# A change to a kernel

A Trainium2 kernel in raw Bass. Each change is traced through the code before it is run; then its result is given, and at the end why.

## The inputs

From the reference program:

~~~python
D_MODEL = 2048
BATCH = 1
SEQ = 256
DEPTH = 1
D_CONV = D_MODEL // 2
CONV_GROUPS = 16
CONV_WIDTH = 3
D_ATTN = D_MODEL - D_CONV
N_HEADS = 8
HEAD_DIM = D_ATTN // N_HEADS
D_MIX = D_CONV + D_ATTN
D_IN = 4 * D_CONV + 4 * D_ATTN
MOBA_BLOCK = 256
MOBA_TOPK = 3
Q_CHUNK = 64
EPS = 1e-6
CONV_WIDTH_2 = D_MODEL // 2
CONV_KERNEL = 31
SSM_WIDTH = D_MODEL // 2
SSM_GROUP = 16
SSM_GROUPS = SSM_WIDTH // SSM_GROUP
SSM_STATE = 64
N_BRANCHES = 2
IN_WIDTH = 2 * CONV_WIDTH_2 + SSM_WIDTH + N_BRANCHES * D_MODEL
PEER_HEADS = 8
PEER_KEYS = 128
PEER_EXPERTS = PEER_KEYS * PEER_KEYS
PEER_QDIM = 256
PEER_HALF = PEER_QDIM // 2
PEER_TOPK = 16
PEER_TOKEN_BLOCK = 128
RMS_EPS = 1e-6
LN_EPS = 1e-5
DT_MIN = 1e-3
DT_MAX = 1e-1
_drawn_inputs = setup_inputs
def setup_inputs(seed=0):
    out = dict(first_inputs(seed))
    for name, value in second_inputs(seed + 1).items():
        if name != "x":
            out[name + "_2"] = value
    return out
def setup_inputs(seed=0):
    import zlib
    import numpy as np
    out = dict(_drawn_inputs(seed))
    spreads = {}
    factors = {'norm_mix_2': 3.772,
     'b_gate_2': 26.162,
     'conv_b_dw_2': 13.373,
     'conv_ln_g_2': 13.105,
     'conv_ln_b_2': 24.348,
     'ssm_a_re_2': 64.0,
     'ssm_a_im_2': 19.653,
     'ssm_log_dt_2': 20.602,
     'ssm_b_re_2': 31.662,
     'ssm_b_im_2': 31.44,
     'ssm_c_re_2': 32.6,
     'ssm_c_im_2': 30.749,
     'norm_final_2': 20.167,
     'norm_ffn_2': 13.841}
    for name, (base, spread) in spreads.items():
        noise = np.random.default_rng([zlib.crc32(name.encode()), seed]).standard_normal(out[name].shape)
        drawn = base * np.exp(spread * noise) if base else spread * noise
        out[name] = __import__('jax').numpy.asarray(drawn.astype(out[name].dtype))
    for name, factor in factors.items():
        out[name] = (out[name] * factor).astype(out[name].dtype)
    return out
~~~

## The kernel

This version passes the check below. Parts that the changes do not touch are left out, as marked.

~~~python
from contextlib import ExitStack, contextmanager
import concourse.bass as bass
import concourse.mybir as mybir
F32 = mybir.dt.float32
F32R = mybir.dt.float32r
I32 = mybir.dt.int32
U32 = mybir.dt.uint32
ALU = mybir.AluOpType
ACT = mybir.ActivationFunctionType
AX_X = mybir.AxisListType.X
P = 128
T = 256
TT = T // P
D = 2048
KD = D // P
HALF = D // 2
KH = HALF // P
# ... lines 18 to 21 left out
GROUPS, STATE, GCH = 64, 64, 16
PAIRS = GROUPS // 2
HPAIRS = PAIRS // 2
CHUNK = 16
CHUNKS = T // CHUNK
TAPS2 = 31
PEER_H, PEER_K, KEYS = 8, 16, 128
# ... lines 29 to 43 left out
ROW = [row_of(s) for s in range(4 * PICKS)]
# ... lines 45 to 47 left out
SLAB = 2048
NSLAB = 4
NHIGH = 2
PSLOTS = 2
SQ = 4
# ... lines 53 to 82 stand in the diff
    def __init__(self, eng, sem):
        self.eng, self.sem, self.n, self.base = eng, sem, 0, 0
    def step(self, ins):
        ins.then_inc(self.sem, 1)
        self.n += 1
    def wait(self, but=0):
        self.eng.wait_ge(self.sem, self.base + (self.n - but))
    def do(self, ins):
        self.step(ins)
        self.wait()
    @contextmanager
    def loop(self, start, end, steps):
        before = self.n
        with self.eng.Fori(start, end) as i:
            self.base, self.n = i * steps + (before - start * steps), 0
            yield i
            assert self.n == steps, (self.n, steps)
        self.base, self.n = 0, before + (end - start) * steps
def build(nc, d):
    ctx = ExitStack()
    with ctx:
        def sb(name, shape, dt=F32):
            return ctx.enter_context(nc.sbuf_tensor(name, shape, dt))
        def sem(name):
            return ctx.enter_context(nc.semaphore(name))
        with nc.sbuf_tensor("weight_low", [P, NSLAB, SLAB], F32R) as w_low, \
                nc.sbuf_tensor("operand_low", [P, KD, T], F32R) as o_low, \
                nc.sbuf_tensor("operand_high", [P, KD, T], F32R) as o_high, \
                nc.sbuf_tensor("weight_high", [P, NHIGH, SLAB], F32R) as w_high:
# ... lines 112 to 115 left out
        slots = sb("slots", [P, 64, T])
        x_t = sb("residual_t", [P, KD, T])
        work = sb("work", [P, 8192])
        scan_ws = sb("scan_ws", [P, 3584])
        ident = sb("ident", [P, P])
        ones = sb("ones", [P, P])
        lam_f = sb("lam_f", [P, 4, PAIRS])
        small = sb("small", [P, 64])
        ps = ctx.enter_context(nc.psum_tensor("ps", [P, 8, 512], F32))
        norm_ws, params = scan_ws[:, 0:2048], scan_ws[:, 3072:3584]
        powers = scan_ws[:, 2048:3072].rearrange("p (c j r) -> p c j r", c=2, j=CHUNK)
        minus_im = scan_ws[:, 512:1024].rearrange("p (j r) -> p j r", j=CHUNK)
        crossed = scan_ws[:, 512:3584].rearrange("p (c x) -> p c x", c=2)[:, :, 0:CHUNK * PAIRS].rearrange("p c (j r) -> p c j r", j=CHUNK)
        slots_f = slots[:, :, :].rearrange("p a b -> p (a b)")
# ... lines 130 to 135 stand in the diff
            return slots_f[:, bass.ds(s * T, n * T)]
        sdev, rstd = norm_ws[:, 0:512], norm_ws[:, 512:1024]
        sq_acc = norm_ws[:, 256:512]
        sq = norm_ws[:, 1024:2048].rearrange("p (a b) -> p a b", a=SQ)
        eps_c, ln_eps_c = small[:, 0:1], small[:, 1:2]
# ... lines 141 to 144 left out
        att_qk, att_v = work[:, 0:512], work[:, 512:768]
        att_vtok = work[:, 768:1024].rearrange("p (a b) -> p a b", a=2)
        att_s, att_p, att_pt = work[:, 1024:1408], work[:, 1408:1792], work[:, 1792:2176]
        b_nat = work[:, 2176:3200].rearrange("p (c r h) -> p c r h", c=2, r=PAIRS)
        mask = work[:, 3200:3584]
# ... lines 150 to 156 stand in the diff
        bt = slots_f[:, 56 * T:64 * T].rearrange("p (c a b) -> p c a b", c=2, a=KH)
        ct = slots_f[:, 48 * T:56 * T].rearrange("p (c a b) -> p c a b", c=2, a=KH)
        subk = slots_f[:, SUBK0 * T:(SUBK0 + 8) * T].rearrange("p (a b) -> p a b", a=16)
        subt = slots_f[:, SUBT0 * T:(SUBT0 + 8) * T].rearrange("p (a b) -> p a b", a=16)
        key_s = x_f.rearrange("p (t a b) -> p t a b", t=TT, a=16)
# ... lines 162 to 178 left out
        ps_m = ps[:, 2:4, :]
        ps_n, ps_s, ps_pt, ps_o = ps[:, 4, :], ps[:, 5, 0:384], ps[:, 6, 0:384], ps[:, 7, 0:T]
        ps_v = ps[:, 0:4, :]
        ps_bu = [ps[:, bank, :] for bank in (4, 5, 6, 7)]
        x_in = [sem(f"x_in{t}") for t in range(TT)]
        raw_landed = [sem(f"raw_landed{b}") for b in range(NSLAB)]
        vec_in, ssm_in, b_in, c_in, subk_in, gain_in = (sem(n) for n in ("vec_in", "ssm_in", "b_in", "c_in", "subk_in", "gain_in"))
        consts_ready, cdiag_cleared, mask_ready = sem("consts_ready"), sem("cdiag_cleared"), sem("mask_ready")
        consts_set, mask_set = sem("consts_set"), sem("mask_set")
        eps_ready = sem("eps_ready")
        proj_done, proj_freed = sem("proj_done"), sem("proj_freed")
# ... lines 190 to 196 stand in the diff
        ssm_coef, bdiag_ready, powers_ready = sem("ssm_coef"), sem("bdiag_ready"), sem("powers_ready")
        head_squared, head_summed, qk_ready, v_copied, v_turned, v_ready = (
            sem(n) for n in ("head_squared", "head_summed", "qk_ready", "v_copied", "v_turned", "v_ready"))
        scores_done, nmax_ready, exp_ready, probs_ready, probs_turned, pt_ready, out_done, out_ready = (
# ... lines 201 to 208 stand in the diff
        zero_ready = sem("zero_ready")
        gathered = [sem(f"gathered{n}") for n in range(ROWS)]
        row_free = [sem(f"row_free{n}") for n in range(ROWS)]
        v_summed, v_read, y_ready, out_squared, out_rooted, normed, stored = (
            sem(n) for n in ("v_summed", "v_read", "y_ready", "out_squared", "out_rooted", "normed", "stored"))
        def freed(n):
            return n + PSLOTS
        M_X = 0
# ... lines 217 to 224 stand in the diff
        for n in range(16):
            for u in tokens_after(n):
                M_TOK.append(M_SUB + 4 + len(M_TOK) + len(M_S))
            if n in SCORE_AFTER:
                M_S.append(M_SUB + 4 + len(M_TOK) + len(M_S))
        block = ctx.enter_context(nc.Block())
        @block.sync
        def _(sp):
# ... lines 233 to 236 left out
            w_in, w_out, w_in2, w_val, w_gate, w_cv, w_out2, w_q = (matrix(n) for n in (
                "w_in", "w_out", "w_in_2", "ssm_w_val_2", "ssm_w_gate_2", "conv_w_out_2", "w_out_2", "peer_w_q_2"))
            def load(w, col, last_tile):
                at = len(slab_ends)
                if at >= NSLAB:
                    sp.wait_ge(proj_done, slab_ends[at - NSLAB])
                n = SLAB // w.shape[1]
                sp.dma_start(w_raw[:, at % NSLAB, :].rearrange("p (k n) -> p k n", n=n),
                             w[:, :, col:col + n]).then_inc(raw_landed[at % NSLAB], 16)
                slab_ends.append(last_tile)
            slab_ends = []
            for t in range(32):
                if t == NSLAB:
                    sp.wait_ge(cdiag_cleared, 1)
                    for c, name in enumerate(("ssm_c_re_2", "ssm_c_im_2")):
                        src = d[name][0].rearrange("(a g) h p -> g h a p", g=8)
                        for g in range(8):
                            sp.dma_start(c_diag[GCH * g:GCH * g + GCH, c, :, STATE * (g % 2):STATE * (g % 2) + STATE],
                                          src[g]).then_inc(c_in, 16)
                    sp.wait_ge(misc_done, M_X + 8)
                    for c, name in enumerate(("ssm_b_re_2", "ssm_b_im_2")):
                        sp.dma_start(b_nat[:, c, :, :], d[name][0].rearrange("(r s) p h -> (s p) r h", s=2)).then_inc(b_in, 16)
                load(w_in, 4 * HALF + P * t, TILE_IN + t + 1)
            for part in (0, 2, 1, 3):
                for t in range(KH):
# ... lines 262 to 275 stand in the diff
            sp.dma_start(subk, d["peer_sub_keys_2"][0].rearrange("h c n e -> n (h c) e")).then_inc(subk_in, 16)
            for t in range(4, 16):
                load(w_out2, P * t, TILE_OUT2 + t + 1)
            for t in range(16):
                load(w_q, P * t, TILE_WQ + t + 1)
# ... lines 281 to 329 left out
        def _(pe):
            slabs = []
            def tile(tile0, t, operand, order=None, ready=None):
                kts = operand.shape[1]
                per = SLAB // kts // P
                n = t % per
                if n == 0:
                    pe.wait_ge(raw_landed[len(slabs) % NSLAB], 16 * (len(slabs) // NSLAB + 1))
                    slabs.append(tile0 + t)
                w = w_raw[:, (len(slabs) - 1) % NSLAB, :].rearrange("p (k n) -> p k n", k=kts)[:, :, n * P:(n + 1) * P]
                pe.wait_ge(proj_freed, tile0 + t + 1)
                order = list(range(kts)) if order is None else order
                for k in order:
                    if ready is not None:
                        pe.wait_ge(*ready(k))
# ... lines 345 to 368 stand in the diff
                    nc.tensor.matmul(ps_s[:, 0:P], ones[:, :], ident[:, :], start=True, stop=True)
            def misc_bank(m, first):
                pe.wait_ge(misc_freed, m if first else m - 1)
                return ps_m[:, m % 2, :]
            def sum_square(n, count, q0, r):
                if n == 0 and r > 1:
                    pe.wait_ge(rooted, r - 1)
                pe.wait_ge(squared, q0 + n + 1)
                nc.tensor.matmul(ps_n[:, 0:T], ones[:, :], sq[:, n % SQ, :], start=(n == 0),
                                 stop=(n == count - 1), skip_group_check=True).then_inc(sq_summed, 1)
# ... lines 379 to 449 left out
            for t in range(16):
                if t == 0:
                    pe.wait_ge(proj_freed, freed(TILE_OUT))
                split_product(SPLIT_OUT + t, order=[*range(KH, KD), *range(KH)],
                              ready=(lambda k: KD + (k - KH if k >= KH else k + KH) + 1) if t == 0 else None)
# ... lines 455 to 457 left out
                for u in range(2 * (t - 4), 2 * (t - 3)) if 4 <= t < 8 else ():
                    bank = misc_bank(M_BC + u, u == 0)
                    c, half = (u // 2) % 2, u % 2
                    for j in range(4):
                        a = 4 * half + j
                        src = b_diag[:, c, 4 * a:4 * a + 4, :].rearrange("p r h -> p (r h)") if u < 4 else c_diag[:, c, a, :]
                        tr = nc.tensor.transpose(bank[:, j * P:(j + 1) * P], src, ident[:, :])
# ... lines 465 to 473 stand in the diff
                            pe.wait_ge(bu_freed, 4 * (a - 1) + j + 1)
                        mm = nc.tensor.matmul(ps_bu[j][:, c * T:(c + 1) * T], bt[32 * j:32 * j + 32, c, a, :],
                                              slot(SSM0 + a)[32 * j:32 * j + 32, :], start=True, stop=True)
                mm.then_inc(bu_done, 1)
            def ssm_outputs(half):
# ... lines 479 to 520 stand in the diff
                        pe.wait_ge(subk_in, 16)
                    bank = misc_bank(M_SUB + u, u == 0)
                    for j in range(4):
                        tr = nc.tensor.transpose(bank[:, j * P:(j + 1) * P], subk[:, 4 * u + j, :], ident[:, :])
                    tr.then_inc(misc_done, 1)
            sum_residual(56, 15)
            def head_scores(h):
                pe.wait_ge(proj_freed, freed(TILE_WQ + 2 * h + 2))
                bank = misc_bank(M_S[h], False)
                for t in range(TT):
                    for c in range(2):
                        mm = nc.tensor.matmul(bank[:, (2 * t + c) * P:(2 * t + c + 1) * P],
                                              slot(2 * h + c)[:, t * P:(t + 1) * P], subt[:, 2 * h + c, :], start=True, stop=True)
                mm.then_inc(misc_done, 1)
            def tokens(u):
                bank = misc_bank(M_TOK[u], u == 0)
# ... lines 537 to 570 left out
        def _(act):
            def act_copy(dst, src):
                return nc.scalar.activation(dst, src, ACT.Copy)
# ... lines 574 to 596 left out
            def split_high(i):
                s = split_slab(i)
                act.wait_ge(raw_landed[s % NSLAB], 16 * (s // NSLAB + 1))
                if i >= NHIGH:
                    act.wait_ge(proj_done, split_tile(i - NHIGH) + 1)
                act_copy(w_high[:, i % NHIGH, :], w_raw[:, s % NSLAB, :]).then_inc(w_high_ready, 1)
            def square(n, q0, src):
                if q0 + n >= SQ:
                    act.wait_ge(sq_summed, q0 if n < SQ else q0 + n - SQ + 1)
                nc.scalar.activation(sq[:, n % SQ, :], src, ACT.Square).then_inc(squared, 1)
# ... lines 607 to 611 left out
            def read_out(tile0, n, dst, func=ACT.Copy, **kw):
                act.wait_ge(proj_done, tile0 + (n + 1))
                return nc.scalar.activation(dst, ps_p[:, n % PSLOTS, :], func, **kw).then_inc(proj_freed, 1)
# ... lines 615 to 686 left out
            def out_squares(tile0, split0, q0, first, per, first_bank, bank_out):
                for n in range(KD):
# ... lines 689 to 694 left out
                    for u in range(per * (n - first), per * (n - first + 1)) if first <= n < first + 4 else ():
                        act.wait_ge(misc_done, first_bank + u + 1)
                        dst, scale = bank_out(u)
                        nc.scalar.activation(dst, ps_m[:, (first_bank + u) % 2, :], ACT.Copy, scale=scale).then_inc(misc_freed, 1)
            def ssm_matrix(u):
                c, half = (u // 2) % 2, u % 2
                dst = (bt if u < 4 else ct)[:, c, 4 * half:4 * half + 4, :].rearrange("p a b -> p (a b)")
# ... lines 702 to 764 stand in the diff
            root(15, 2, D, summed=acc_summed)
            def scores_out(h):
                m = M_S[h]
                act.wait_ge(misc_done, m + 1)
                act_copy(x_f.rearrange("p (t a) -> p t a", t=TT)[:, :, 2 * h * KEYS:2 * (h + 1) * KEYS],
                         ps_m[:, m % 2, :].rearrange("p (t a) -> p t a", t=TT)).then_inc(misc_freed, 1)
            def tokens_out(u):
                act.wait_ge(misc_done, M_TOK[u] + 1)
                dst, t, g = (y_tok, h_tok)[u // 8], (u // 4) % 2, u % 4
# ... lines 774 to 804 left out
        def _(dve):
# ... lines 806 to 824 left out
            def split_low(i):
                s = split_slab(i)
                dve.wait_ge(w_high_ready, i + 1)
                v.tensor_tensor(w_low[:, s % NSLAB, :], w_raw[:, s % NSLAB, :], w_high[:, i % NHIGH, :], ALU.subtract).then_inc(w_low_ready, 1)
            def invert_root(r):
                dve.wait_ge(rooted, r)
                v.reciprocal(rstd[:, 0:T], sdev[:, 0:T]).then_inc(rstd_ready, 1)
                dve.wait_ge(rstd_ready, r)
            def scale_residual(r, c0, operand):
                invert_root(r)
                for k in range(KD):
                    v.scalar_tensor_tensor(out=operand[:, k, :], in0=x_t[:, k, :], scalar=params[:, k + c0:k + c0 + 1],
                                           in1=rstd[:, 0:T], op0=ALU.mult, op1=ALU.mult).then_inc(h_scaled, 1)
# ... lines 838 to 978 left out
            def conv_tap(tap):
                lag = 2 - tap
                for n in range(KH):
# ... lines 982 to 985 left out
                    else:
                        ins = v.scalar_tensor_tensor(out=y[:, lag:T], in0=u[:, 0:T - lag], scalar=w, in1=y[:, lag:T],
# ... lines 988 to 1046 left out
            for k in range(KD):
                src, dst = (Q0 + k, KH + k) if k < KH else (HC0 + k - KH, k - KH)
# ... lines 1049 to 1051 left out
            def add_residual(tile0, split0, q0):
                for n in range(KD + 2):
# ... lines 1054 to 1056 left out
                    if n == 3:
                        dve.wait_ge(squared, q0 + 2)
                        v.tensor_tensor(sq_acc, sq[:, 0, :], sq[:, 1, :], ALU.add).then_inc(sq_summed, 2)
                    elif n > 3:
                        dve.wait_ge(squared, q0 + n - 1)
                        dve.wait_ge(sq_summed, q0 + n - 2)
                        v.tensor_tensor(sq_acc, sq_acc, sq[:, (n - 2) % SQ, :], ALU.add).then_inc(sq_summed, 1)
# ... lines 1064 to 1070 stand in the diff
            prod = [norm_ws[:, 1024 + 512 * n:1536 + 512 * n] for n in range(2)]
            def scan(half):
                dve.wait_ge(bu_freed, 16 * (half + 1))
                pairs = slice(HPAIRS * half, HPAIRS * half + HPAIRS)
                def rotate(here, source, j, width):
                    by_re, by_im = (prod[n][:, 0:2 * HPAIRS * width].rearrange("p (c r k) -> p c r k", c=2, r=HPAIRS) for n in range(2))
                    part = lambda c: source[:, c].unsqueeze(1).broadcast_to([P, 2, HPAIRS, width])
                    power = lambda table: table[:, :, j, pairs].unsqueeze(3).broadcast_to([P, 2, HPAIRS, width])
                    own.wait()
                    own.step(v.tensor_tensor(by_re, part(0), power(powers), ALU.mult))
                    own.step(v.tensor_tensor(by_im, part(1), power(crossed), ALU.mult))
                    own.wait(1)
                    own.step(v.tensor_tensor(here, here, by_re, ALU.add))
                    own.wait()
# ... lines 1085 to 1168 stand in the diff
            def best16(src, val, idx):
                n = range(len(src))
                for half in range(2):
                    at = slice(8 * half, 8 * half + 8)
# ... lines 1173 to 1191 left out
            def experts(t, first, last):
# ... lines 1193 to 1210 left out
                ins = v.scalar_tensor_tensor(out=ids, in0=tk_e1[:, at], scalar=float(KEYS), in1=tk_e2[:, at], op0=ALU.mult, op1=ALU.add)
# ... lines 1212 to 1313 left out
~~~

## The check

Each version is built for the chip and then run in the instruction-level simulator with its race detector on. The run must end, and the outputs must be finite and agree with the reference within bounds. A version can fail by a data race, a semaphore race, a deadlock, NaN or inf, wrong values, a read of memory that it has not written, or a refusal by the build. The simulator fills memory that was never written with NaN and refuses most reads of bytes that still belong to an earlier tile.

## Change 1, to the kernel above

~~~diff
--- before.py
+++ after.py
@@ -53,30 +53,45 @@
 TILE_IN = 0
 TILE_OUT = TILE_IN + 64
 TILE_IN2 = TILE_OUT + 16
-TILE_VG = TILE_IN2 + 56
-TILE_CV = TILE_VG + 32
-TILE_OUT2 = TILE_CV + 16
+TILE_GATE = TILE_IN2 + 24
+TILE_CV = TILE_IN2 + 56
+TILE_VG = TILE_CV + 16
+TILE_OUT2 = TILE_VG + 32
 TILE_WQ = TILE_OUT2 + 16
 TILES = TILE_WQ + 16
 PLAIN = 2
-SPLIT_OUT, SPLIT_OUT2 = 64 - PLAIN, 80 - PLAIN
-SPLIT_TILES = [*range(TILE_IN + PLAIN, TILE_IN + 64), *range(TILE_OUT, TILE_OUT + 16), *range(TILE_OUT2, TILE_OUT2 + 16)]
-SLAB_OUT2 = 64 + 16 + 56 + 16 + 8
+SPLIT_OUT = 64 - PLAIN
+SPLIT_GATE = SPLIT_OUT + 16
+SPLIT_VG = SPLIT_GATE + 32
+SPLIT_OUT2 = SPLIT_VG + 16
+SPLIT_SLABS = [*range(PLAIN, 80), *range(80 + 24, 80 + 56), *range(80 + 56 + 8, 80 + 56 + 8 + 32)]
+SPLIT_TILES = [*range(TILE_IN + PLAIN, TILE_IN2), *range(TILE_GATE, TILE_CV), *range(TILE_VG + 1, TILE_OUT2, 2),
+               *range(TILE_OUT2, TILE_WQ)]
+O_OUT, O_GATE, O_Z, O_OUT2 = KD, 2 * KD, 3 * KD, 3 * KD + KH
 def split_in(t):
     return t - PLAIN
 def split_tile(i):
     return SPLIT_TILES[i]
 def split_slab(i):
-    return i + PLAIN if i < SPLIT_OUT2 else SLAB_OUT2 + i - SPLIT_OUT2
+    return SPLIT_SLABS[i]
 Q0, K0, V0, ZA0, HC0, CG0, BG0, ZC0 = range(0, 64, 8)
-GLU0, SIG0, SSM0, GA0, GB0, CONV0 = 0, 8, 16, 24, 40, 56
-VAL0 = 8
+GLU0, SIG0, SSM0, GA0, CONV0, LNSQ0 = 0, 8, 16, 24, 8, 56
+def gb(n):
+    return 40 + n if n < KH else n - KH
+def val(u):
+    return (8, 12, 48, 52)[u % 4]
+BRANCH = [("glu", 0), ("sig", 0), ("glu", 1), ("sig", 1), *(("ssm", n) for n in range(4)),
+          *((kind, n) for n in range(2, 8) for kind in ("glu", "sig")), *(("ssm", n) for n in range(4, 8))]
+BRANCH_COL = {"glu": 0, "sig": HALF, "ssm": 2 * HALF}
+BRANCH_SLOT = {"glu": GLU0, "sig": SIG0, "ssm": SSM0}
 SUBK0, SUBT0 = 40, 16
 TOPK0 = 48
 C_NORM, C_MIX, C_FFN, C_COUT, C_AOUT, C_CONV, C_QG, C_KG = 0, 16, 32, 48, 56, 64, 88, 89
 C_GATE, C_CB, C_LNG, C_LNB, C_SKIP = 128, 160, 168, 176, 184
 C_TAP = 256
-LN_MEAN, LN_VAR, LN_OUT = 22, 25, 29
+LN_MEAN, LN_SQUARE, LN_VAR, LN_OUT = 22, 25, 26, 30
+SSM_OUT, SSM_IN, SSM_GELU, SSM_OUT_CV = 1, 9, 10, 13
+LOW_BESIDE = (1, 2, 3, 4, 6, 7, 8, 9, 11)
 LAM_AFTER = 14
 MAGIC = 12582912.0
 class Chain:
@@ -130,6 +145,7 @@
         x_f = x_t[:, :, :].rearrange("p a b -> p (a b)")
         op_a, op_b = opnd[:, 0], opnd[:, 1]
         normed_in = slots[:, 24:40, :]
+        ln_rstd = norm_ws[:, 256:512]
         def slot(s, n=1):
             if isinstance(s, int):
                 return slots_f[:, s * T:(s + n) * T]
@@ -150,7 +166,6 @@
         b_diag = work[:, 4096:6144].rearrange("p (c r h) -> p c r h", c=2, r=PAIRS)
         c_diag = work[:, 6144:8192].rearrange("p (c a b) -> p c a b", c=2, a=KH)
         xs = work[:, :].rearrange("p (j c r k) -> p j c r k", j=CHUNK, c=2, r=HPAIRS)
-        glu_pad = work[:, 0:KH * (T + TAPS2 - 1)].rearrange("p (a b) -> p a b", a=KH)
         h_tok = work[:, 0:4096].rearrange("p (a b) -> p a b", a=TT)
         y_tok = work[:, 4096:8192].rearrange("p (a b) -> p a b", a=TT)
         vec = slots_f[:, 60 * T:62 * T].rearrange("p (a b) -> p a b", a=4)
@@ -190,7 +205,7 @@
         w_high_ready, w_low_ready = sem("w_high_ready"), sem("w_low_ready")
         o_high_ready, o_low_ready = sem("o_high_ready"), sem("o_low_ready")
         misc_done, misc_freed = sem("misc_done"), sem("misc_freed")
-        bu_done, bu_freed = sem("bu_done"), sem("bu_freed")
+        bu_done, bu_freed, cy_done = sem("bu_done"), sem("bu_freed"), sem("cy_done")
         squared, sq_summed, acc_summed = sem("squared"), sem("sq_summed"), sem("acc_summed")
         rooted, rstd_ready, h_scaled = sem("rooted"), sem("rstd_ready"), sem("h_scaled")
         dve_step = sem("dve_step")
@@ -201,8 +216,8 @@
             sem(n) for n in ("scores_done", "nmax_ready", "exp_ready", "probs_ready", "probs_turned", "pt_ready",
                              "out_done", "out_ready"))
         za_silu, yconv_raw, y_final = sem("za_silu"), sem("yconv_raw"), sem("y_final")
-        scanned, ssm_sum, z_ready, glu_ready, conv_done, centred, ln_scaled, conv_act = (
-            sem(n) for n in ("scanned", "ssm_sum", "z_ready", "glu_ready", "conv_done", "centred", "ln_scaled", "conv_act"))
+        scanned, ssm_sum, z_ready, conv_done, centred, ln_scaled, conv_act = (
+            sem(n) for n in ("scanned", "ssm_sum", "z_ready", "conv_done", "centred", "ln_scaled", "conv_act"))
         val_gated, merged = sem("val_gated"), sem("merged")
         picks_ready, best_ready, best_exp, dots_ready, gelu_ready, w_ready, diag_ready = (
             sem(n) for n in ("picks_ready", "best_ready", "best_exp", "dots_ready", "gelu_ready", "w_ready", "diag_ready"))
@@ -217,8 +232,7 @@
         M_VEC = M_X + 8
         M_LAM = M_VEC + 1
         M_BC = M_LAM + 1
-        M_CY = [M_BC + 8, M_BC + 12]
-        M_SUB = M_CY[1] + 4
+        M_SUB = M_BC + 8
         M_TOK, M_S = list(range(M_SUB + 4, M_SUB + 12)), []
         def tokens_after(n):
             return (8, 9) if n == 1 else (10, 11) if n == 2 else (12, 13) if n == 3 else (14, 15) if n == 5 else ()
@@ -262,14 +276,15 @@
                     load(w_in, part * HALF + P * t, TILE_IN + len(slab_ends) + 1)
             for t in range(16):
                 load(w_out, P * t, TILE_OUT + t + 1)
-            for t in range(56):
-                load(w_in2, 2 * HALF + P * t if t < 8 else P * (t - 8) if t < 24 else P * t, TILE_IN2 + t + 1)
-            for g in range(4):
-                for m, w in enumerate((w_val, w_gate)):
-                    for b in range(2):
-                        load(w, g * 512 + 256 * b, TILE_VG + 8 * g + 4 * m + 2 * b + 2)
+            for t, (kind, n) in enumerate(BRANCH):
+                load(w_in2, BRANCH_COL[kind] + P * n, TILE_IN2 + t + 1)
+            for t in range(32):
+                load(w_in2, 3 * HALF + P * t, TILE_GATE + t + 1)
             for j in range(8):
                 load(w_cv, 256 * j, TILE_CV + 2 * j + 2)
+            for u in range(8):
+                for m, w in enumerate((w_val, w_gate)):
+                    load(w, 256 * u, TILE_VG + 4 * u + 2 * m + 2)
             for t in range(4):
                 load(w_out2, P * t, TILE_OUT2 + t + 1)
             sp.wait_ge(merged, KD)
@@ -345,24 +360,26 @@
                     mm = nc.tensor.matmul(ps_p[:, t % PSLOTS, :], w[:, k, :], operand[:, k, :], start=(k == order[0]),
                                           stop=(k == order[-1]))
                 mm.then_inc(proj_done, 1)
-            def split_product(i, order=None, ready=None):
-                t = split_tile(i)
-                slabs.append(t)
+            def split_product(i, sub=0, kts=KD, order=None, ready=None, place=lambda k: k):
+                per = SLAB // kts // P
+                t = split_tile(i) - (per - 1) + sub
+                if sub == 0:
+                    slabs.append(t)
                 at = split_slab(i) % NSLAB
-                high = w_high[:, i % NHIGH, :].rearrange("p (k n) -> p k n", k=KD)
-                low = w_low[:, at, :].rearrange("p (k n) -> p k n", k=KD)
+                high, low = (w.rearrange("p (k n) -> p k n", k=kts)[:, :, sub * P:(sub + 1) * P]
+                             for w in (w_high[:, i % NHIGH, :], w_low[:, at, :]))
                 out = ps_p[:, (t - TILE_IN) % PSLOTS, :]
-                order = list(range(KD)) if order is None else order
+                order = list(range(kts)) if order is None else order
                 pe.wait_ge(w_high_ready, i + 1)
                 pe.wait_ge(proj_freed, t + 1)
                 for k in order:
                     if ready is not None:
                         pe.wait_ge(o_low_ready, ready(k))
-                    nc.tensor.matmul(out, high[:, k, :], o_high[:, k, :], start=(k == order[0]), stop=False)
-                    nc.tensor.matmul(out, high[:, k, :], o_low[:, k, :], start=False, stop=False)
+                    nc.tensor.matmul(out, high[:, k, :], o_high[:, place(k), :], start=(k == order[0]), stop=False)
+                    nc.tensor.matmul(out, high[:, k, :], o_low[:, place(k), :], start=False, stop=False)
                 pe.wait_ge(w_low_ready, i + 1)
                 for k in order:
-                    mm = nc.tensor.matmul(out, low[:, k, :], o_high[:, k, :], start=False, stop=(k == order[-1]))
+                    mm = nc.tensor.matmul(out, low[:, k, :], o_high[:, place(k), :], start=False, stop=(k == order[-1]))
                 mm.then_inc(proj_done, 1)
             def keep_clock(n):
                 for _ in range(n):
@@ -465,9 +482,10 @@
                     tr.then_inc(misc_done, 1)
             sum_residual(32, 12)
             pe.wait_ge(proj_freed, freed(TILE_IN2))
-            for t in range(8):
-                tile(TILE_IN2, t, op_a, ready=(lambda k: (h_scaled, KD + k + 1)) if t == 0 else None)
             def ssm_inputs(a):
+                pe.wait_ge(proj_freed, freed(TILE_IN2 + BRANCH.index(("ssm", a)) + 1))
+                if a == 4:
+                    pe.wait_ge(ssm_sum, 4)
                 for c in range(2):
                     for j in range(4):
                         if c == 0 and a > 0:
@@ -479,42 +497,47 @@
                 pe.wait_ge(scanned, half + 1)
                 for n in range(4):
                     a = 4 * half + n
-                    bank = misc_bank(M_CY[half] + n, n == 0)
                     for c in range(2):
                         for j in range(4):
-                            mm = nc.tensor.matmul(bank[32 * j:32 * j + 32, 0:T].rearrange("p (j k) -> p j k", j=CHUNK), ct[:, c, a, 32 * j:32 * j + 32],
+                            mm = nc.tensor.matmul(ps_bu[n][32 * j:32 * j + 32, 0:T].rearrange("p (j k) -> p j k", j=CHUNK), ct[:, c, a, 32 * j:32 * j + 32],
                                                   xs[:, :, c, 4 * n + j, :], start=(c == 0), stop=(c == 1))
-                    mm.then_inc(misc_done, 1)
+                    mm.then_inc(cy_done, 1)
             pe.wait_ge(misc_freed, M_BC + 8)
-            pe.wait_ge(proj_freed, freed(TILE_IN2 + 8))
-            ssm_inputs(0)
-            for t in range(8, 56):
-                tile(TILE_IN2, t, op_a)
-                if t in (8, 9, 10):
-                    ssm_inputs(t - 7)
-                elif t == 27:
+            first = BRANCH.index(("ssm", 0)) + 1
+            for t in range(len(BRANCH)):
+                tile(TILE_IN2, t, normed_in, ready=(lambda k: (h_scaled, KD + k + 1)) if t == 0 else None)
+                if first <= t < first + 4:
+                    ssm_inputs(t - first)
+            for t in range(32):
+                split_product(SPLIT_GATE + t, ready=(lambda k: O_GATE + k + 1) if t == 0 else None)
+                if t == SSM_OUT:
+                    pe.wait_ge(bu_freed, 16)
                     ssm_outputs(0)
-                    ssm_inputs(4)
-                elif t in (28, 29, 30):
-                    ssm_inputs(t - 23)
-                elif t == 47:
-                    ssm_outputs(1)
-            for t in range(32):
-                tile(TILE_VG, t, op_b[:, 0:KH, :], ready=(lambda k: (z_ready, k + 1)) if t == 0 else None)
-                if t == LN_MEAN:
+                elif SSM_IN <= t < SSM_IN + 4:
+                    ssm_inputs(t - SSM_IN + 4)
+                elif t == LN_MEAN:
                     pe.wait_ge(conv_done, 1)
                     pe.wait_ge(rooted, 12)
+                    pe.wait_ge(bu_freed, 32)
                     for n in range(KH):
                         mm = nc.tensor.matmul(ps_n[:, 0:T], ones[:, :], slot(CONV0 + n), start=(n == 0), stop=(n == KH - 1))
                     mm.then_inc(centred, 1)
-                if t == LN_VAR:
+                elif t == LN_VAR:
+                    pe.wait_ge(rooted, 13)
                     for n in range(KH):
-                        sum_square(n, KH, 48, 14)
-            pe.wait_ge(proj_freed, freed(TILE_CV))
+                        pe.wait_ge(squared, 48 + n + 1)
+                        nc.tensor.matmul(ps_n[:, 0:T], ones[:, :], slot(LNSQ0 + n), start=(n == 0),
+                                         stop=(n == KH - 1)).then_inc(sq_summed, 1)
             for t in range(16):
-                tile(TILE_CV, t, op_b[:, KH:KD, :], ready=(lambda k: (conv_act, k + 1)) if t == 0 else None)
+                tile(TILE_CV, t, slots[:, CONV0:CONV0 + KH, :], ready=(lambda k: (conv_act, k + 1)) if t == 0 else None)
+                if t == SSM_OUT_CV:
+                    pe.wait_ge(rooted, 14)
+                    ssm_outputs(1)
+            for i in range(16):
+                for m in range(2):
+                    split_product(SPLIT_VG + i, m, KH, ready=(lambda k: O_Z + k + 1) if i == m == 0 else None)
             for t in range(16):
-                split_product(SPLIT_OUT2 + t, ready=(lambda k: 2 * KD + k + 1) if t == 0 else None)
+                split_product(SPLIT_OUT2 + t, ready=(lambda k: O_OUT2 + k + 1) if t == 0 else None, place=lambda k: (k + KH) % KD)
                 if 11 <= t < 15:
                     u = t - 11
                     if u == 0:
@@ -702,63 +725,75 @@
                 return dst, (-1.0 if u >= 4 and c == 1 else 1.0)
             out_squares(TILE_OUT, SPLIT_OUT, 32, 4, 2, M_BC, ssm_matrix)
             root(12, 1, D, summed=acc_summed)
-            for t in range(8):
-                read_out(TILE_IN2, t, slot(SSM0 + t))
+            for k in range(KD):
+                act.wait_ge(h_scaled, KD + k + 1)
+                act_copy(o_high[:, k, :], normed_in[:, k, :]).then_inc(o_high_ready, 1)
             def ssm_inputs(a):
                 act.wait_ge(bu_done, a + 1)
                 for j in range(4):
                     act_copy(xs[:, :, :, (4 * a + j) % HPAIRS, :].rearrange("p j c k -> p c j k"),
                              ps_bu[j].rearrange("p (c k j) -> p c j k", c=2, k=CHUNKS)).then_inc(bu_freed, 1)
-            def ssm_gelu(half):
-                for n in range(4):
-                    act.wait_ge(ssm_sum, 4 * half + n + 1)
-                    nc.scalar.activation(op_b[:, 4 * half + n, :], slot(SSM0 + 4 * half + n),
-                                         ACT.Gelu_apprx_tanh).then_inc(z_ready, 1)
-            ssm_inputs(0)
-            for t in range(8):
-                read_out(TILE_IN2 + 8, t, slot(GLU0 + t))
-                if t < 3:
-                    ssm_inputs(t + 1)
-            for t in range(8):
-                read_out(TILE_IN2 + 16, t, slot(SIG0 + t), ACT.Sigmoid)
+            def ssm_gelu(a):
+                act.wait_ge(ssm_sum, a + 1)
+                nc.scalar.activation(slot(SSM0 + a), slot(SSM0 + a), ACT.Gelu_apprx_tanh).then_inc(z_ready, 1)
+            def z_high(a):
+                act.wait_ge(z_ready, a + 1)
+                act_copy(o_high[:, a, :], slot(SSM0 + a)).then_inc(o_high_ready, 1)
+            first = BRANCH.index(("ssm", 0)) + 1
+            for t, (kind, n) in enumerate(BRANCH):
+                read_out(TILE_IN2, t, slot(BRANCH_SLOT[kind] + n), ACT.Sigmoid if kind == "sig" else ACT.Copy)
+                if first <= t < first + 4:
+                    ssm_inputs(t - first)
+                if t >= len(BRANCH) - 2:
+                    split_high(SPLIT_GATE + t - (len(BRANCH) - 2))
             for t in range(32):
-                read_out(TILE_IN2 + 24, t, slot(GA0 + t), ACT.Sigmoid, bias=params[:, C_GATE + t:C_GATE + t + 1])
-                if t in (3, 4, 5, 6):
-                    ssm_inputs(t + 1)
-                elif t == 7:
-                    ssm_gelu(0)
-                elif t == 25:
-                    ssm_gelu(1)
-            for n in range(32):
-                g, t = n // 8, n % 8
-                if t == 0 and g > 1:
-                    act.wait_ge(val_gated, g - 1)
-                if n == 0:
-                    act.wait_ge(glu_ready, 1)
-                read_out(TILE_VG, n, slot(VAL0 * (1 - g % 2) + t), ACT.Copy if t < 4 else ACT.Sigmoid)
-                if n == LN_MEAN:
+                dst = slot(GA0 + t) if t < KD else slot(gb(t - KD))
+                read_out(TILE_GATE, t, dst, ACT.Sigmoid, bias=params[:, C_GATE + t:C_GATE + t + 1])
+                if t < 30:
+                    split_high(SPLIT_GATE + t + 2)
+                if SSM_IN <= t < SSM_IN + 4:
+                    ssm_inputs(t - SSM_IN + 4)
+                elif SSM_GELU + 3 <= t < SSM_GELU + 7:
+                    ssm_gelu(t - SSM_GELU - 3)
+                elif t == LN_MEAN:
                     act.wait_ge(centred, 1)
                     act.wait_ge(rstd_ready, 12)
                     nc.scalar.activation(sdev[:, 0:T], ps_n[:, 0:T], ACT.Copy, scale=1.0 / HALF).then_inc(rooted, 1)
-                elif n == LN_VAR - 1:
+                elif t == LN_SQUARE:
                     act.wait_ge(centred, 2)
                     for k in range(KH):
-                        square(k, 48, slot(CONV0 + k))
-                elif n == LN_VAR:
+                        nc.scalar.activation(slot(LNSQ0 + k), slot(CONV0 + k), ACT.Square).then_inc(squared, 1)
+                elif t == LN_VAR:
                     root(14, 56, HALF, ln_eps_c)
-                elif n == LN_OUT:
+                elif t == LN_OUT:
                     for k in range(KH):
                         act.wait_ge(ln_scaled, k + 1)
-                        nc.scalar.activation(op_b[:, KH + k, :], slot(CONV0 + k), ACT.Silu,
+                        nc.scalar.activation(slot(CONV0 + k), slot(CONV0 + k), ACT.Silu,
                                              bias=params[:, C_LNB + k:C_LNB + k + 1]).then_inc(conv_act, 1)
             act.wait_ge(proj_done, TILE_CV)
-            for k in range(KD):
-                if k == KH:
-                    for n in range(2):
-                        split_high(SPLIT_OUT2 + n)
-                    act.wait_ge(proj_done, TILE_OUT2)
-                act.wait_ge(merged, k + 1)
-                act_copy(o_high[:, k, :], op_a[:, k, :]).then_inc(o_high_ready, 1)
+            for a in range(4):
+                z_high(a)
+            for n in range(2):
+                split_high(SPLIT_VG + n)
+            for a in range(4, 8):
+                ssm_gelu(a)
+                z_high(a)
+            def merged_high(n):
+                act.wait_ge(merged, n + 1)
+                act_copy(o_high[:, (n + KH) % KD, :], slot(GA0 + n)).then_inc(o_high_ready, 1)
+            for t in range(32):
+                u, m = t // 4, t % 4
+                if m == 0 and u >= 4:
+                    act.wait_ge(val_gated, u - 3)
+                read_out(TILE_VG, t, slot(val(u) + m), ACT.Copy if m < 2 else ACT.Sigmoid)
+                if t % 2 == 1:
+                    split_high(SPLIT_VG + t // 2 + 2)
+                if m == 3 and 1 <= u < 5:
+                    merged_high(2 * u - 2)
+                    merged_high(2 * u - 1)
+            act.wait_ge(proj_done, TILE_OUT2)
+            for n in range(KH, KD):
+                merged_high(n)
             def keys_out(u):
                 return subt[:, 4 * u:4 * u + 4, :].rearrange("p a b -> p (a b)"), 1.0
             out_squares(TILE_OUT2, SPLIT_OUT2, 56, 11, 1, M_SUB, keys_out)
@@ -1064,7 +1099,10 @@
                     if n < KD - 2:
                         split_low(split0 + n + 2)
             add_residual(TILE_OUT, SPLIT_OUT, 32)
-            scale_residual(12, C_MIX, op_a)
+            scale_residual(12, C_MIX, normed_in)
+            def operand_low(count, src, dst):
+                dve.wait_ge(o_high_ready, count)
+                v.tensor_tensor(o_low[:, dst, :], src, o_high[:, dst, :], ALU.subtract).then_inc(o_low_ready, 1)
             own.wait()
             dve.wait_ge(h_scaled, 2 * KD)
             own.do(v.tensor_scalar(minus_im, powers[:, 1], -1.0, None, ALU.mult))
@@ -1085,84 +1123,111 @@
                     own.step(v.tensor_tensor(here, here, by_im, ALU.add))
                 for j in range(1, CHUNK):
                     rotate(xs[:, j], xs[:, j - 1], 0, CHUNKS)
+                    if half == 1:
+                        beside_scan(j)
                 last = xs[:, CHUNK - 1]
                 for k in range(1, CHUNKS):
                     rotate(last[:, :, :, k:k + 1], last[:, :, :, k - 1:k], CHUNK - 1, 1)
                 for j in range(CHUNK - 1):
                     rotate(xs[:, j, :, :, 1:CHUNKS], last[:, :, :, 0:CHUNKS - 1], j, CHUNKS - 1)
+                    if half == 0 and j == 11:
+                        split_low(SPLIT_GATE)
+                    if half == 1:
+                        beside_carry(j)
                 own.wait()
                 v.tensor_copy(small[:, 41 + half:42 + half], small[:, 0:1]).then_inc(scanned, 1)
             def skip_sum(half):
                 for n in range(4):
-                    a, m = 4 * half + n, M_CY[half] + n
-                    dve.wait_ge(misc_done, m + 1)
+                    a = 4 * half + n
+                    dve.wait_ge(cy_done, a + 1)
                     u = slot(SSM0 + a).rearrange("p (k j) -> p k j", j=CHUNK)
                     own.do(v.scalar_tensor_tensor(out=u, in0=u, scalar=params[:, C_SKIP + a:C_SKIP + a + 1],
-                                                  in1=ps_m[:, m % 2, 0:T].rearrange("p (j k) -> p k j", j=CHUNK),
+                                                  in1=ps_bu[n][:, 0:T].rearrange("p (j k) -> p k j", j=CHUNK),
                                                   op0=ALU.mult, op1=ALU.add))
                     v.tensor_copy(small[:, 44:45], small[:, 0:1]).then_inc(ssm_sum, 1)
-                    v.tensor_copy(small[:, 45:46], small[:, 0:1]).then_inc(misc_freed, 1)
-            scan(0)
-            skip_sum(0)
-            scan(1)
-            skip_sum(1)
-            dve.wait_ge(misc_done, M_CY[1] + 4)
-            dve.wait_ge(proj_freed, freed(TILE_IN2 + 24))
-            own.step(v.memset(glu_pad[:, :, 0:TAPS2 - 1], 0.0))
-            own.do(v.tensor_tensor(glu_pad[:, :, TAPS2 - 1:], slots[:, GLU0:GLU0 + KH, :], slots[:, SIG0:SIG0 + KH, :], ALU.mult))
-            v.tensor_copy(small[:, 51:52], small[:, 0:1]).then_inc(glu_ready, 1)
-            for n in range(KH):
-                last = TAPS2 - 1
-                w = params[:, C_TAP + last * KH + n:C_TAP + last * KH + n + 1]
-                own.step(v.tensor_scalar(slot(CONV0 + n), glu_pad[:, n, last:last + T], w, params[:, C_CB + n:C_CB + n + 1],
-                                         ALU.mult, ALU.add))
-            def taps(first, last):
-                with own.loop(first, last, KH) as tap:
-                    for n in range(KH):
-                        own.wait(KH - 1)
-                        own.step(v.scalar_tensor_tensor(out=slot(CONV0 + n), in0=glu_pad[:, n, bass.ds(tap, T)],
-                                                        scalar=params[:, bass.ds(tap * KH + (C_TAP + n), 1)], in1=slot(CONV0 + n),
-                                                        op0=ALU.mult, op1=ALU.add))
-            def gate_values(g):
-                dve.wait_ge(proj_freed, freed(TILE_VG + 8 * g + 8))
-                val = VAL0 * (1 - g % 2)
-                own.do(v.tensor_tensor(slot(val, 4), slot(val, 4), slot(val + 4, 4), ALU.mult))
-                v.tensor_tensor(slot(GB0 + 4 * g, 4), slot(GB0 + 4 * g, 4), slot(val, 4), ALU.mult).then_inc(val_gated, 1)
-            taps(0, 10)
-            taps(10, 17)
-            gate_values(0)
-            taps(17, 23)
-            gate_values(1)
-            taps(23, TAPS2 - 1)
-            own.wait()
-            v.tensor_copy(small[:, 43:44], small[:, 0:1]).then_inc(conv_done, 1)
-            dve.wait_ge(rooted, 13)
-            conv = slots[:, CONV0:CONV0 + KH, :]
-            own.do(v.tensor_tensor(conv, conv, sdev[:, 0:T].unsqueeze(1).broadcast_to([P, KH, T]), ALU.subtract))
-            v.tensor_copy(small[:, 46:47], small[:, 0:1]).then_inc(centred, 1)
-            v.tensor_copy(small[:, 47:48], small[:, 0:1]).then_inc(rstd_ready, 1)
-            gate_values(2)
-            invert_root(14)
-            for n in range(KH):
-                v.scalar_tensor_tensor(out=slot(CONV0 + n), in0=slot(CONV0 + n), scalar=params[:, C_LNG + n:C_LNG + n + 1],
-                                       in1=rstd[:, 0:T], op0=ALU.mult, op1=ALU.mult).then_inc(ln_scaled, 1)
-            gate_values(3)
-            dve.wait_ge(val_gated, 4)
-            def operand_low(k):
-                dve.wait_ge(o_high_ready, 2 * KD + k + 1)
-                v.tensor_tensor(o_low[:, k, :], op_a[:, k, :], o_high[:, k, :], ALU.subtract).then_inc(o_low_ready, 1)
-            for n in range(KD):
+            def conv(first, count, low):
+                for n in range(first, first + count):
+                    dve.wait_ge(proj_freed, freed(TILE_IN2 + BRANCH.index(("sig", n)) + 1))
+                    own.step(v.tensor_tensor(slot(GLU0 + n), slot(GLU0 + n), slot(SIG0 + n), ALU.mult))
+                for lag in range(TAPS2):
+                    for n in range(first, first + count):
+                        own.wait(count - 1)
+                        w = params[:, C_TAP + (TAPS2 - 1 - lag) * KH + n:C_TAP + (TAPS2 - 1 - lag) * KH + n + 1]
+                        u, y = slot(GLU0 + n), slot(CONV0 + n)
+                        if lag == 0:
+                            own.step(v.tensor_scalar(y, u, w, params[:, C_CB + n:C_CB + n + 1], ALU.mult, ALU.add))
+                        else:
+                            own.step(v.scalar_tensor_tensor(out=y[:, lag:T], in0=u[:, 0:T - lag], scalar=w, in1=y[:, lag:T],
+                                                            op0=ALU.mult, op1=ALU.add))
+                    if low is not None and lag % 4 == 3:
+                        split_low(SPLIT_GATE + low + lag // 4)
+                own.wait()
+            def centre():
+                dve.wait_ge(rooted, 13)
+                acc = slots[:, CONV0:CONV0 + KH, :]
+                own.do(v.tensor_tensor(acc, acc, sdev[:, 0:T].unsqueeze(1).broadcast_to([P, KH, T]), ALU.subtract))
+                v.tensor_copy(small[:, 46:47], small[:, 0:1]).then_inc(centred, 1)
+                v.tensor_copy(small[:, 47:48], small[:, 0:1]).then_inc(rstd_ready, 1)
+            def scale_conv():
+                dve.wait_ge(rooted, 14)
+                v.reciprocal(ln_rstd, sdev[:, 0:T]).then_inc(rstd_ready, 1)
+                dve.wait_ge(rstd_ready, 14)
+                for n in range(KH):
+                    v.scalar_tensor_tensor(out=slot(CONV0 + n), in0=slot(CONV0 + n), scalar=params[:, C_LNG + n:C_LNG + n + 1],
+                                           in1=ln_rstd, op0=ALU.mult, op1=ALU.mult).then_inc(ln_scaled, 1)
+            def gate_conv(n):
                 dve.wait_ge(proj_done, TILE_CV + n + 1)
                 v.tensor_tensor(slot(GA0 + n), slot(GA0 + n), ps_p[:, n % PSLOTS, :], ALU.mult).then_inc(proj_freed, 1)
-                dve.wait_ge(proj_freed, freed(TILE_CV + n + 1))
-                v.tensor_tensor(op_a[:, n, :], slot(GA0 + n), slot(GB0 + n), ALU.add).then_inc(merged, 1)
-                if n >= KH:
-                    operand_low(n - KH)
-                if n == KD - 2:
-                    split_low(SPLIT_OUT2)
-            for k in range(KH, KD):
-                operand_low(k)
-            split_low(SPLIT_OUT2 + 1)
+            def beside_scan(j):
+                if j in LOW_BESIDE:
+                    split_low(SPLIT_GATE + 23 + LOW_BESIDE.index(j))
+                elif j == 5:
+                    centre()
+                elif j == 10:
+                    scale_conv()
+            def beside_carry(j):
+                if 1 <= j < CHUNK - 2:
+                    gate_conv(j - 1)
+                if j == 7:
+                    for a in range(4):
+                        operand_low(O_Z + a + 1, slot(SSM0 + a), a)
+            def gate_values(u):
+                dve.wait_ge(proj_freed, freed(TILE_VG + 4 * u + 4))
+                own.do(v.tensor_tensor(slot(val(u), 2), slot(val(u), 2), slot(val(u) + 2, 2), ALU.mult))
+                v.tensor_tensor(slot(gb(2 * u), 2), slot(gb(2 * u), 2), slot(val(u), 2), ALU.mult).then_inc(val_gated, 1)
+                dve.wait_ge(val_gated, u + 1)
+                v.tensor_tensor(slot(GA0 + 2 * u, 2), slot(GA0 + 2 * u, 2), slot(gb(2 * u), 2), ALU.add).then_inc(merged, 2)
+            def merged_low(n):
+                operand_low(O_OUT2 + n + 1, slot(GA0 + n), (n + KH) % KD)
+            for k in range(KD):
+                operand_low(O_GATE + k + 1, normed_in[:, k, :], k)
+            conv(0, 1, None)
+            conv(1, 1, None)
+            scan(0)
+            split_low(SPLIT_GATE + 1)
+            conv(2, 2, 2)
+            skip_sum(0)
+            conv(4, 2, 9)
+            conv(6, 2, 16)
+            v.tensor_copy(small[:, 43:44], small[:, 0:1]).then_inc(conv_done, 1)
+            scan(1)
+            gate_conv(13)
+            split_low(SPLIT_VG)
+            skip_sum(1)
+            gate_conv(14)
+            gate_conv(15)
+            for a in range(4, 8):
+                operand_low(O_Z + a + 1, slot(SSM0 + a), a)
+            split_low(SPLIT_VG + 1)
+            for u in range(8):
+                split_low(SPLIT_VG + 2 * u + 2)
+                gate_values(u)
+                split_low(SPLIT_VG + 2 * u + 3)
+                if 1 <= u < 5:
+                    merged_low(2 * u - 2)
+                    merged_low(2 * u - 1)
+            for n in range(KH, KD):
+                merged_low(n)
             add_residual(TILE_OUT2, SPLIT_OUT2, 56)
             scale_residual(15, C_FFN, op_b)
             s4 = tk_s.rearrange("p (h c k) -> p h c k", h=PEER_H, c=2)
~~~

### Trace

1. Inventory, in diff order.
   - Tile, split and slab constants are renumbered. Slot maps `gb`, `val`, `BRANCH`, `LNSQ0` and `CONV0 = 8` appear, along with LN/SSM positions.
   - `ln_rstd` is added. `glu_pad` and `glu_ready` go. `cy_done` is added. `M_CY` goes.
   - Sync: the loads are reordered.
   - PE: `split_product` gains `sub`, `kts` and `place`. The gates and VG become split products. CV precedes VG and reads slots 8..15. The waits `freed(TILE_IN2 + 8)` and `freed(TILE_CV)` are removed.
   - ACT: new o_high copies, z copies, split_high places and `merged_high`.
   - DVE: the convolution is done from slots, with splits, `centre`, `scale_conv` and `gate_conv` inside `scan(1)`, then `gate_values` and merge.

2. Constants. TILE_IN2=80, GATE=104, CV=136, VG=152, OUT2=184, WQ=200. Slabs: 80 + 24 + 32 = 136, CV takes 136..143, VG 144..159, OUT2 160..175. `SPLIT_SLABS` has 78+32+32=142 entries. `SPLIT_TILES` has 78+32+16+16=142. SPLIT_GATE=78, VG=110, OUT2=126 match. For i=110, `split_tile` is 153, per=2, and sub 0 and 1 give tiles 152 and 153. The load end `TILE_VG+4u+2m+2` gives 154, which equals 153+1.

3. Do operand counts agree? O_GATE=32, O_Z=48, O_OUT2=56, end 72. ACT raises `o_high_ready` by 16, 8 and 16, and DVE follows each. z goes to places 0..7 after `act.wait_ge(proj_done, TILE_CV)`. Merged n=0..7 go to places 8..15, which VG does not read. n=8..15 go to 0..7 after `proj_done` TILE_OUT2. `place` matches. Closed.

4. Does the gate read_out destroy normed_in (slots 24..39)? The first write is gate tile 0 into slot 24, after `proj_done` 105. That tile needed o_low_ready 48, so every DVE read of normed_in is done, and the IN2 tiles precede on PE, whose matmuls complete in program order. Safe.

5. Slots 0..15. `conv` multiplies GLU by SIG into slots 0..7, then lag 0 overwrites the SIG slot (CONV0+n). For count=2, the first lag-0 step waits for n-1=1 step, its own product; the second waits for two. Each later lag waits for its own predecessor. Gate tile 24 writes slot 0 only after ACT passed `centred` 1 at t=22, which PE raises after `conv_done`. VG tile 0 writes slot 8 after CV has finished reading. Both hold.

6. Slots 48..63. LNSQ (56..63) replaces bt at t=25, after ACT saw bu_done 8. `val(2)`=48 replaces ct during VG, after `ssm_outputs(1)` at CV t=13. subk (40..47) loads after merged 16. These are ordered.

7. PSUM banks 4..7. `ssm_outputs(0)` waits for bu_freed 16, and `ssm_inputs(4)` for ssm_sum 4. LN_MEAN writes bank 4 after bu_freed 32, LN_VAR after rooted 13, and `ssm_outputs(1)` after rooted 14. No overlap. In norm_ws, the part of sdev used here is 0..255 and ln_rstd 256..511, while prod starts at 1024 and crossed at 512, so they are disjoint.

8. Deadlock over the split order? DVE lows: 0 in `scan(0)` at j=11, 1 after it, 2..8, 9..15 and 16..22 in the convs (lags 3..27, seven each), 23..31 beside the scan. `centre` at j=5 needs PE past t=22, with low 22 done. ACT at t=25 issues split_high 27 before waiting for centred 2, so j=6 is served. `scale_conv` at j=10 needs root 14, after product 26, whose low came at j=4. j=11 takes low 31, from ACT t=29. CV t=13 waits for scanned 2, and gate_conv 0..12 run at carry j=1..13. VG: `split_low(VG+2)` needs ACT t=1, and the later ones follow alike. No cycle found.

9. `proj_freed` has two incrementing engines: ACT in `read_out`, DVE in `gate_conv` and presumably `add_residual`, whose lines are left out. Tile t waits for count t+1, i.e. tiles up to t-2 freed plus PSLOTS. That is meaningful only if frees come in tile order, so each change of engine needs an ordering.
   - GATE to CV: ACT frees 135, DVE frees 136. The removed line `pe.wait_ge(proj_freed, freed(TILE_CV))` guarded the old change of engine.
   - CV to VG: VG tile 0 needs o_low_ready 56, raised by DVE after `gate_conv(15)`. Ordered on DVE's queue.
   - VG to OUT2: OUT2 needs merged 16, and the DVE merge waited for `freed(TILE_VG + 32)`. Ordered.

10. Is GATE to CV closed by something else? Tile 136 waits for `proj_freed` 137, i.e. tiles 0..134 freed. It then waits for conv_act 1..8. ACT raises conv_act at `t == LN_OUT` = 30, after read_out(30) but before read_out(31), which frees tile 135. So tile 136 can finish with tile 135 still unread by ACT.
    DVE then runs `gate_conv(0)` at carry j=1, waiting only for `proj_done` 137, and raises `proj_freed`. Its previous ACT-side waits are w_high_ready for gate 31 (ACT t=29) and rooted 14, both before read_out(31). The first DVE wait that implies it is `operand_low(O_Z + 1, ...)` at j=7, too late.

11. Consequence in numbers: with tiles 0..134 freed the count is 137. Tile 137 waits for 138. Either ACT's increment for tile 135 or DVE's for tile 136 can supply it. If DVE's comes first, PE writes bank 1 (137%2) while ACT still has to read tile 135 from bank 1. The ready argument is given only for t=0, and no PE wait stands between CV tiles 0 and 1. The engines are independent and ordered only through semaphores, as the Trainium skill's architecture page states, so nothing closes this. In usual timing ACT reads 135 early and the values would be right, but the wait remains ambiguous.

12. Other removals: `freed(TILE_IN2 + 8)` is replaced by per-a waits in `ssm_inputs`, where all frees are ACT's. `glu_ready` is replaced by the conv_done/centred chain. misc_freed stays on ACT after M_CY's removal.

13. Forecast: slots, banks, counts and split order hold. The fault is the lost hand-over wait on `proj_freed` between gate tile 135 (ACT) and CV tile 136 (DVE). The wait of tile 137 can be met by unordered increments of two engines, so the race detector should report a semaphore race. A bank 1 data race is its consequence and ranks second.

Verdict before the run: it fails with a semaphore race (chance of passing: 14 in 100).

### Result

The version failed with a semaphore race.

~~~text
SemaphoreRace: DVE (I-16056) increments semaphore 119:proj_freed from 138 to 139 and is not ordered after PE (I-9240)'s wait for it >= 138, which can be met by Activation (I-13411) (incremented it to 138) and also by this update: on hardware the wait may pass after either.
~~~

## Trying a fix

Step 10, with step 11's count, found it. The wait for at least 138 is PE's for tile 137; ACT's 138 frees tile 135, DVE's 138 to 139 is `gate_conv(0)`. The repair must put ACT's last gate increment before any CV product, as the deleted `freed(TILE_CV)` wait did.

~~~diff
--- before.py
+++ after.py
@@ -529,4 +529,5 @@
                         nc.tensor.matmul(ps_n[:, 0:T], ones[:, :], slot(LNSQ0 + n), start=(n == 0),
                                          stop=(n == KH - 1)).then_inc(sq_summed, 1)
+            pe.wait_ge(proj_freed, freed(TILE_CV))
             for t in range(16):
                 tile(TILE_CV, t, slots[:, CONV0:CONV0 + KH, :], ready=(lambda k: (conv_act, k + 1)) if t == 0 else None)
~~~

`freed(TILE_CV)` is 138, which only ACT can supply before tile 136 finishes. `gate_conv(0)` then follows that wait through `proj_done` 137, so its increment is also ordered after the ones tile 137 counts. ACT's read of tile 135 needs low 31 and `ln_scaled`, both issued before the carry loop, so no cycle appears. CV to VG and VG to OUT2 recount as ordered. The remaining risk is a second fault hidden in left-out lines. Chance of passing: 82 in 100.

The patched version passed the check.

The run confirms the cause, in the simulator only: the patched version was not run on a chip. The patch cures the fault. It gives up the overlap of tile 136's products with the Silu activations at `t == LN_OUT` and with ACT's read of tile 135, and keeps the new order of phases. The try's word "must" is too strict: a wait for `freed(TILE_CV)` on DVE before `gate_conv(0)` would also order DVE's increment after the one that tile 137's wait counts. That version was not run. The cause's "as the deleted `freed(TILE_CV)` wait did" needs a correction: before the change that wait stood after the VG tiles, so it guarded ACT's last VG increment.

## Why change 1 failed

The deciding rule, from the message and from how the race detector judges a wait for at least a count, is that an increment the wait did not count, but by which it can also be met, must be ordered after the wait, or after the increments that it counted. Before the change, the wait for `freed(TILE_CV)` gave that order between the last VG tile, freed by ACT, and the first CV tile, freed by DVE.

A chip could be harmed: if DVE's increment came first, PE could write bank 1 while tile 135 is unread. The Trainium skill's PSUM page says software must guard a bank, and the chip does not arbitrate. The failing run did not show that order.

The trace in hindsight. The forecast was right and the cause is the real one. Steps 9 to 11 decided it, and they hold. The result settles the doubt whether ordinary timing would hide the fault: Activation came first here and the detector still objected. The bank 1 overwrite of step 11 is the same fault's consequence; the patched version removes it by having PE wait for ACT's last gate increment first. Step 9 presumed DVE's frees in `add_residual`, whose lines are left out; the verdict does not rest on them.

To carry over. When phases that free a shared PSUM ring are reordered, find each place where the engine that increments the free semaphore changes, and check that the new engine's first increment is ordered after the old engine's last one, or after every wait that it could wrongly meet. A wait of the consumer for the old engine's full count, placed before the work that the new engine's increment follows, is one way to get this.
